# A change to a kernel

A Trainium2 kernel in Tile. Each change is traced through the code before it is run; then its result is given, and at the end why.

## The reference

~~~python
import math
import jax, jax.numpy as jnp
from jax import lax
import numpy as np
D_MODEL = 1024
BATCH = 1
SEQ = 1024
DEPTH = 2
GRID_W = 64
NUM_MIXERS = 2
HEAD_DIM = 64
MIX_WIDTH = D_MODEL
A_HEADS = MIX_WIDTH // HEAD_DIM
A_WIN_ROWS = 8
A_WIN_COLS = 16
B_Q_HEADS = MIX_WIDTH // HEAD_DIM
B_KV_HEADS = 4
B_QBLK = 128
ROPE_THETA = 10000.0
ROPE_SECTION = HEAD_DIM // 2
PLE_DIM = 256
NORM_EPS = 1e-6
kernel_name = "hybrid_natten_gqa_axial_rope_encoder"
def rms_norm(x, g):
    xf = x.astype(jnp.float32)
    y = xf * lax.rsqrt(jnp.mean(xf * xf, axis=-1, keepdims=True) + NORM_EPS)
    return (y * g.astype(jnp.float32)).astype(x.dtype)
def _na_indices(rows):
    win_r = min(A_WIN_ROWS, rows)
    win_c = A_WIN_COLS
    r = np.arange(rows)
    c = np.arange(GRID_W)
    rs = np.clip(r - win_r // 2, 0, rows - win_r)
    cs = np.clip(c - win_c // 2, 0, GRID_W - win_c)
    key_r = rs[:, None] + np.arange(win_r)[None, :]
    key_c = cs[:, None] + np.arange(win_c)[None, :]
    idx = key_r[:, None, :, None] * GRID_W + key_c[None, :, None, :]
    idx = idx.reshape(rows, GRID_W, win_r * win_c).astype(np.int32)
    dr = (key_r - r[:, None] + (A_WIN_ROWS - 1)).astype(np.int32)
    dc = (key_c - c[:, None] + (A_WIN_COLS - 1)).astype(np.int32)
    return idx, dr, dc
def mixer_a(h, w_in, rpb, w_out):
    b, s, _ = h.shape
    rows = s // GRID_W
    idx_np, dr, dc = _na_indices(rows)
    nk = idx_np.shape[-1]
    proj = h @ w_in
    q, k, v, gate = jnp.split(proj, 4, axis=-1)
    to_heads = lambda t: t.reshape(b, s, A_HEADS, HEAD_DIM).transpose(0, 2, 1, 3)
    q, k, v = to_heads(q), to_heads(k), to_heads(v)
    bias = rpb[:, dr[:, None, :, None], dc[None, :, None, :]]
    bias = bias.reshape(A_HEADS, rows, GRID_W, nk).transpose(1, 0, 2, 3)
    q_blk = q.reshape(b, A_HEADS, rows, GRID_W, HEAD_DIM).transpose(2, 0, 1, 3, 4)
    idx = jnp.asarray(idx_np)
    scale = 1.0 / math.sqrt(HEAD_DIM)
    def row_block(args):
        qb, ib, bb = args
        flat = ib.reshape(-1)
        kg = jnp.take(k, flat, axis=2).reshape(b, A_HEADS, GRID_W, nk, HEAD_DIM)
        vg = jnp.take(v, flat, axis=2).reshape(b, A_HEADS, GRID_W, nk, HEAD_DIM)
        sc = jnp.einsum('bhqd,bhqnd->bhqn', qb, kg).astype(jnp.float32) * scale
        sc = sc + bb.astype(jnp.float32)[None]
        pr = jax.nn.softmax(sc, axis=-1).astype(vg.dtype)
        return jnp.einsum('bhqn,bhqnd->bhqd', pr, vg)
    o = lax.map(row_block, (q_blk, idx, bias))
    o = o.transpose(1, 0, 3, 2, 4).reshape(b, s, MIX_WIDTH)
    return (o * jax.nn.silu(gate)) @ w_out
def _axial_rope(seq):
    t = jnp.arange(seq)
    row = (t // GRID_W).astype(jnp.float32)
    col = (t % GRID_W).astype(jnp.float32)
    n_freq = ROPE_SECTION // 2
    inv = jnp.power(ROPE_THETA, -jnp.arange(n_freq, dtype=jnp.float32) * 2.0 / ROPE_SECTION)
    ang_r = row[:, None] * inv[None, :]
    ang_c = col[:, None] * inv[None, :]
    return jnp.cos(ang_r), jnp.sin(ang_r), jnp.cos(ang_c), jnp.sin(ang_c)
def _rotate(x, cos, sin):
    x1, x2 = jnp.split(x, 2, axis=-1)
    return jnp.concatenate([x1 * cos - x2 * sin, x2 * cos + x1 * sin], axis=-1)
def _apply_axial_rope(x, tabs):
    cos_r, sin_r, cos_c, sin_c = tabs
    xf = x.astype(jnp.float32)
    xr = _rotate(xf[..., :ROPE_SECTION], cos_r, sin_r)
    xc = _rotate(xf[..., ROPE_SECTION:], cos_c, sin_c)
    return jnp.concatenate([xr, xc], axis=-1).astype(x.dtype)
def mixer_b(h, w_in, q_norm_g, k_norm_g, w_out):
    b, s, _ = h.shape
    group = B_Q_HEADS // B_KV_HEADS
    kv_w = B_KV_HEADS * HEAD_DIM
    proj = h @ w_in
    q, k, v, gate = jnp.split(proj, [MIX_WIDTH, MIX_WIDTH + kv_w, MIX_WIDTH + 2 * kv_w], axis=-1)
    q = rms_norm(q.reshape(b, s, B_Q_HEADS, HEAD_DIM), q_norm_g).transpose(0, 2, 1, 3)
    k = rms_norm(k.reshape(b, s, B_KV_HEADS, HEAD_DIM), k_norm_g).transpose(0, 2, 1, 3)
    v = v.reshape(b, s, B_KV_HEADS, HEAD_DIM).transpose(0, 2, 1, 3)
    tabs = _axial_rope(s)
    q = _apply_axial_rope(q, tabs)
    k = _apply_axial_rope(k, tabs)
    nb = s // B_QBLK
    q_blk = q.reshape(b, B_KV_HEADS, group, nb, B_QBLK, HEAD_DIM).transpose(3, 0, 1, 2, 4, 5)
    scale = 1.0 / math.sqrt(HEAD_DIM)
    def q_block(qb):
        sc = jnp.einsum('bkgqd,bksd->bkgqs', qb, k).astype(jnp.float32) * scale
        pr = jax.nn.softmax(sc, axis=-1).astype(v.dtype)
        return jnp.einsum('bkgqs,bksd->bkgqd', pr, v)
    o = lax.map(q_block, q_blk)
    o = o.transpose(1, 0, 4, 2, 3, 5).reshape(b, s, MIX_WIDTH)
    return (o * jax.nn.silu(gate)) @ w_out
def setup_inputs(seed: int = 0) -> dict:
    key = jax.random.key(seed)
    ks = jax.random.split(key, 16)
    n_a = (DEPTH + NUM_MIXERS - 1) // NUM_MIXERS
    n_b = DEPTH // NUM_MIXERS
    kv_w = B_KV_HEADS * HEAD_DIM
    b_in_w = 2 * MIX_WIDTH + 2 * kv_w
    nrm = lambda k, shape, fan: jax.random.normal(k, shape, jnp.float32) * (fan ** -0.5)
    gain = lambda k, shape: 1.0 + 0.05 * jax.random.normal(k, shape, jnp.float32)
    return {
        "x": jax.random.normal(ks[0], (BATCH, SEQ, D_MODEL), jnp.float32),
        "p": jax.random.normal(ks[1], (DEPTH, BATCH, SEQ, PLE_DIM), jnp.float32),
        "norm_g": gain(ks[2], (DEPTH, D_MODEL)),
        "a_w_in": nrm(ks[3], (n_a, D_MODEL, 4 * MIX_WIDTH), D_MODEL),
        "a_rpb": 0.1 * jax.random.normal(ks[4], (n_a, A_HEADS, 2 * A_WIN_ROWS - 1, 2 * A_WIN_COLS - 1), jnp.float32),
        "a_w_out": nrm(ks[5], (n_a, MIX_WIDTH, D_MODEL), MIX_WIDTH),
        "b_w_in": nrm(ks[6], (n_b, D_MODEL, b_in_w), D_MODEL),
        "b_q_norm": gain(ks[7], (n_b, HEAD_DIM)),
        "b_k_norm": gain(ks[8], (n_b, HEAD_DIM)),
        "b_w_out": nrm(ks[9], (n_b, MIX_WIDTH, D_MODEL), MIX_WIDTH),
        "ple_norm_g": gain(ks[10], (DEPTH, D_MODEL)),
        "ple_w_gate": nrm(ks[11], (DEPTH, D_MODEL, D_MODEL), D_MODEL),
        "ple_w_proj": nrm(ks[12], (DEPTH, PLE_DIM, D_MODEL), PLE_DIM),
        "final_norm_g": gain(ks[13], (D_MODEL,)),
    }
def reference(x, p, norm_g, a_w_in, a_rpb, a_w_out, b_w_in, b_q_norm, b_k_norm,
              b_w_out, ple_norm_g, ple_w_gate, ple_w_proj, final_norm_g):
    for i in range(DEPTH):
        h = rms_norm(x, norm_g[i])
        j = i // NUM_MIXERS
        if i % NUM_MIXERS == 0:
            y = mixer_a(h, a_w_in[j], a_rpb[j], a_w_out[j])
        else:
            y = mixer_b(h, b_w_in[j], b_q_norm[j], b_k_norm[j], b_w_out[j])
        x = x + y
        g = jax.nn.sigmoid(rms_norm(x, ple_norm_g[i]) @ ple_w_gate[i])
        x = x + g * (p[i] @ ple_w_proj[i])
    return rms_norm(x, final_norm_g)
_drawn_inputs = setup_inputs
def setup_inputs(seed=0):
    import zlib
    import numpy as np
    out = dict(_drawn_inputs(seed))
    spreads = {}
    factors = {'norm_g': 7.064, 'a_rpb': 8.0, 'b_q_norm': 8.0, 'b_k_norm': 8.0, 'ple_norm_g': 122.44}
    for name, (base, spread) in spreads.items():
        noise = np.random.default_rng([zlib.crc32(name.encode()), seed]).standard_normal(out[name].shape)
        drawn = base * np.exp(spread * noise) if base else spread * noise
        out[name] = __import__('jax').numpy.asarray(drawn.astype(out[name].dtype))
    for name, factor in factors.items():
        out[name] = (out[name] * factor).astype(out[name].dtype)
    return out
~~~

## The kernel

This version passes the check below. Parts that the changes do not touch are left out, as marked.

~~~python
import math
from contextlib import ExitStack
import numpy as np
import concourse.bass as bass
import concourse.tile as tile
from concourse import mybir
from concourse._compat import with_exitstack
from concourse.masks import make_identity
F32 = mybir.dt.float32
F32R = mybir.dt.float32r
BF16 = mybir.dt.bfloat16
I32 = mybir.dt.int32
AF = mybir.ActivationFunctionType
ALU = mybir.AluOpType
AX = mybir.AxisListType
PSUM = bass.MemoryType.PSUM
DRAM = bass.MemoryType.DRAM
NT = 8
KC = 8
D = 1024
HD = 64
NH = 16
EPS = 1e-6
BIG = 1e30
POOL1 = 4
POOL2 = 4
# ... lines 27 to 32 stand in the diff
        names += [("av", q, u) for u in range(2)]
    names += [("aqk", h) for h in range(16)]
    names += [("ag", p) for p in range(8)]
    for g in range(4):
        names += [("bq", g, u) for u in range(2)]
    for i in range(2):
        names += [("bkv", i, u) for u in range(2)]
    names += [("bg", p) for p in range(8)]
    for l in range(2):
        for hf in range(2):
# ... lines 43 to 52 left out
def lay_out(inp):
    g = {k: np.asarray(v) for k, v in inp.items()}
    W = np.empty((len(UNIT), 128, 1024), np.float32)
    def put(keys, cols, per):
        blk = cols.reshape(cols.shape[0] // 128, 128, -1).transpose(1, 0, 2)
        for u, key in enumerate(keys):
            W[UNIT[key]] = blk[:, u * per:(u + 1) * per].reshape(128, -1)
# ... lines 60 to 66 left out
    bq, bk, bv, bg = bw[:, :1024], bw[:, 1024:1280], bw[:, 1280:1536], bw[:, 1536:]
# ... lines 68 to 77 left out
        for hf in range(2):
# ... lines 79 to 90 left out
    rs = np.clip(r - 4, 0, 8)
# ... lines 92 to 112 left out
def trunk(ctx, tc, x, wts, rpb, gains, hgains, mask, rope, out):
# ... lines 114 to 116 left out
    wp1 = ctx.enter_context(tc.tile_pool(name="wp1", bufs=POOL1))
# ... lines 118 to 129 left out
    class Weights:
        def __init__(self):
            self.q = []
            self.staged = 0
            self.split = 0
            self.st = {}
            self.live = {0: 0, 1: 0, 2: 0, 3: 0}
            self.cap = {0: 99, 1: POOL1, 2: 0, 3: 0}
            self.alloc = {1: lambda: [wp1.tile([128, 1024], F32R, name=f"w{c}1") for c in "hl"]}
            self.clock = 0
            self.tiles = {}
            self.hold = None
            self.free_ht = False
            self.age = 3
            self.lag = 3
            self.last = -9
# ... lines 146 to 160 left out
        def pump(self, force=False):
            self.clock += 1
            self.stage(force)
            if self.split >= self.staged:
                return
            key, pid = self.q[self.split]
            if self.live[pid] >= self.cap[pid] or not (force or self.clock - self.st[key][1] >= self.age):
                return
            s, _ = self.st.pop(key)
            if key[0] == "y":
                t = key[2]
                s = s[:, :896].rearrange("p (k c) -> p k c", c=128)
                act.activation(HTh[:, t, 0:7], s, AF.Copy)
                dve.tensor_tensor(HTl[:, t, 0:7], s, HTh[:, t, 0:7], ALU.subtract)
                self.tiles[key] = (None, None, 0)
            else:
                hi, lo = self.alloc[pid]()
                act.activation(hi, s, AF.Copy)
                pool.tensor_tensor(lo, s, hi, ALU.subtract)
                self.tiles[key] = (hi, lo, pid)
                self.live[pid] += 1
            self.split += 1
            self.last = self.clock
# ... lines 184 to 193 left out
    WQ = Weights()
    WQ.hold = ("bg", 0)
    q = WQ.q
    q += [(("av", 0, 0), 1), (("av", 0, 1), 1), (("aqk", 0), 1)]
    for h in range(16):
        if h % 2 == 0:
            q.append((("ag", h // 2), 1))
        if h < 15:
            q.append((("aqk", h + 1), 1))
# ... lines 203 to 214 left out
    q += [(("bkv", 0, 0), 1), (("bkv", 0, 1), 1), (("bq", 0, 0), 1), (("bq", 0, 1), 1), (("bg", 0), 1)]
    for gi in range(4):
        if gi > 0:
            q.append((("bg", 2 * gi), 1))
        if gi == 1:
            q += [(("bkv", 1, u), 1) for u in range(2)]
        if gi < 3:
# ... lines 222 to 249 stand in the diff
        spent = done = 0.0
# ... lines 251 to 257 stand in the diff
                d = dense.pop(0)
                d[0]()
                spent += d[1]
                if d[2]:
# ... lines 262 to 268 stand in the diff
        st = {}
        items = []
        for k0, k1 in chunks(KC, kstep):
            def f(k0=k0, k1=k1):
                if k0 == 0:
                    st["ps"] = alloc()
                wh, wl = WQ.get(key)
                rh = HTh[:, 4 * hf:4 * hf + 4]
                rl = HTl[:, 4 * hf:4 * hf + 4]
                for k in range(k0, k1):
                    c = slice(k * 128, (k + 1) * 128)
                    split3(st["ps"], wh[:, c], wl[:, c], rh[:, :, k, :], rl[:, :, k, :], k == 0, k == KC - 1)
                if k1 == KC:
                    if release:
                        WQ.done(*release)
                    evac(st["ps"])
            items.append((f, 650.0 * (k1 - k0), k1 == KC))
        return items
    def proj_N(keys, t, ncol, alloc, evac, release=(), kstep=4):
        st = {}
        items = []
        per = 1024 // ncol
        nk = per * len(keys)
        for k0, k1 in chunks(nk, kstep):
            def f(k0=k0, k1=k1):
                if k0 == 0:
                    st["ps"] = alloc()
                for k in range(k0, k1):
                    wh, wl = WQ.get(keys[k // per])
                    c = slice((k % per) * ncol, (k % per + 1) * ncol)
                    split3(st["ps"], HTh[:, t, k, :], HTl[:, t, k, :], wh[:, c], wl[:, c], k == 0, k == nk - 1)
                if k1 == nk:
                    if release:
                        WQ.done(*release)
                    evac(st["ps"])
            items.append((f, 3 * (ncol / 2.4 + 3) * (k1 - k0), k1 == nk))
        return items
# ... lines 306 to 311 left out
    def norms(sb, stat, n, xns, xts, gt, eng):
        wk = sb.tile([128, 8], F32, name="wkn", bufs=2)
        dve.tensor_scalar(stat[:, 2:2 + n], stat[:, 0:n], 1.0 / D, EPS, op0=ALU.mult, op1=ALU.add)
        rsqrt(stat[:, 4:4 + n], stat[:, 2:2 + n], wk)
        for i in range(n):
            r = stat[:, 4 + i:5 + i]
            if eng[i]:
                dve.scalar_tensor_tensor(xns[i], xts[i], r, gt, op0=ALU.mult, op1=ALU.mult)
            else:
                act.activation(xns[i], xts[i], AF.Copy, scale=r)
                pool.tensor_tensor(xns[i], xns[i], gt, ALU.mult)
    def to_ht(pt, t, xn, cs=(0, 1)):
        for c in cs:
# ... lines 325 to 327 left out
            act.activation(HTh[:, t, 4 * c:4 * c + 4], ps, AF.Copy)
            dve.tensor_tensor(HTl[:, t, 4 * c:4 * c + 4], ps, HTh[:, t, 4 * c:4 * c + 4], ALU.subtract)
    def head_end(sb, h, hf, rs, Ops, ylive, layer, gg):
        pair = h // 2
        b = (h % 2) * 64
        if h % 2 == 0:
            Y = sb.tile([128, 512], F32, name="Y", bufs=2)
            rb = sb.tile([128, 512], F32, name="rb", bufs=2)
            ylive[pair, hf] = (Y, rb)
        Y, rb = ylive[pair, hf]
        rinv = sb.tile([128, 4], F32, name="rinv", bufs=2)
        dve.reciprocal(rinv, rs)
# ... lines 340 to 348 stand in the diff
        del ylive[pair, hf]
        def fin_last():
            dve.tensor_tensor(Y, Y, G, ALU.mult)
            dve.tensor_tensor(Y, Y, rb, ALU.mult)
            y3 = Y.rearrange("p (t c) -> p t c", t=4)
            ts = slice(4 * hf, 4 * hf + 4)
            act.activation(HTh[:, ts, 7, :], y3, AF.Copy)
            dve.tensor_tensor(HTl[:, ts, 7, :], y3, HTh[:, ts, 7, :], ALU.subtract)
        def fin():
            pool.tensor_tensor(Y, Y, G, ALU.mult)
            pool.tensor_tensor(Y, Y, rb, ALU.mult)
            sync.dma_start(yD[layer][4 * hf:4 * hf + 4, :, pair, :].rearrange("t p c -> p t c"),
                           Y.rearrange("p (t c) -> p t c", t=4))
        return fin_last if pair == 7 else fin
    def gate_items(key, pair, hf, alloc, sb, gg):
        def evac(ps):
            th = sb.tile([128, 512], F32, name="th", bufs=2)
# ... lines 366 to 374 stand in the diff
        for hf in range(2):
            for t in range(NT):
                def f(hf=hf, t=t):
                    ps = alloc()
                    wh, wl = WQ.get(("pp", l, hf))
                    for u in range(2):
                        ph, pl = WQ.get(("pt", l, u))
                        c = slice(u * 512, (u + 1) * 512)
                        s = slice(t * 128, (t + 1) * 128)
                        split3(ps, ph[:, s], pl[:, s], wh[:, c], wl[:, c], u == 0, u == 1)
                    o = sb.tile([128, 512], F32, name="th", bufs=2)
                    act.activation(o, ps, AF.Copy)
                    act.dma_start(ppD[l][t, :, hf * 512:(hf + 1) * 512], o)
                    if t == NT - 1:
                        WQ.done(("pp", l, hf))
                        if hf == 1:
# ... lines 391 to 411 stand in the diff
            one = es.enter_context(tc.tile_pool(name="aone", bufs=1))
            pd = es.enter_context(tc.tile_pool(name="apd", bufs=2, space=PSUM))
            psS = es.enter_context(tc.tile_pool(name="aps", bufs=2, space=PSUM))
            psT = es.enter_context(tc.tile_pool(name="apt", bufs=2, space=PSUM))
            psO = es.enter_context(tc.tile_pool(name="apo", bufs=2, space=PSUM))
            V = one.tile([128, NT, 4, 128], F32R, name="V")
            PTh = one.tile([128, NT * 3, 128], F32R, name="PTh")
            PTl = one.tile([128, NT * 3, 128], F32R, name="PTl")
            MK = one.tile([128, 5, 128], F32, name="MK")
            def dalloc():
# ... lines 422 to 424 left out
            gg, ylive = {}, {}
            QS, KA, KB, TB, RS, SP, OP = {}, {}, {}, {}, {}, {}, {}
            later = Later()
            def v_items(qd, t):
                keys = [("av", qd, 0), ("av", qd, 1)]
                def evac(ps):
                    v = ps.rearrange("p (h d) -> p h d", h=4)
                    act.activation(V[:, t, :, 0:64], v, AF.Copy)
                    dve.tensor_tensor(V[:, t, :, 64:128], v, V[:, t, :, 0:64], ALU.subtract)
                return [d[0] for d in proj_N(keys, t, 256, valloc, evac, release=keys if t == NT - 1 else ())]
            def qk_evac(h, hf):
                def evac(ps):
# ... lines 437 to 441 left out
                    lo, hi = slice(0, 64), slice(64, 128)
# ... lines 443 to 465 left out
            def f_S(h, j):
                k0, k1 = near(j)
                n = (k1 - k0 + 1) * 128
                ps = psS.tile([128, 512], F32, name="s")
                qt = QS[h][:, j * 128:(j + 1) * 128]
                ks = slice(k0 * 128, (k1 + 1) * 128)
                mm(ps[:, :n], qt, KA[h][:, ks], True, False)
                mm(ps[:, :n], qt, KB[h][:, ks], False, True)
                if j == 0:
                    RS[h] = sb.tile([128, 8], F32, name="rs", bufs=3)
                    tb = TB[h][:, 2:5:2]
                elif j == NT - 1:
                    tb = TB[h][:, 0:3:2]
                else:
                    tb = TB[h][:, 1:4]
                sp = sb.tile([128, 384], F32, name="sp", bufs=3)
                mn = sb.tile([128, 1], F32, name="mn", bufs=3)
                dve.tensor_tensor_reduce(out=sp[:, :n].rearrange("p (k c) -> p k c", c=128),
                                         in0=ps[:, :n].rearrange("p (k c) -> p k c", c=128), in1=tb,
                                         scale=1.0, scalar=1e38, op0=ALU.add, op1=ALU.min, accum_out=mn)
                SP[h, j] = (sp, mn)
            def f_E(h, j):
                k0, k1 = near(j)
                n = (k1 - k0 + 1) * 128
                sp, mn = SP[h, j]
                act.activation(sp[:, :n], sp[:, :n], AF.Exp, bias=mn, scale=-1.0, accum_out=RS[h][:, j:j + 1])
# ... lines 492 to 523 left out
            with ExitStack() as e2:
                ini = e2.enter_context(tc.tile_pool(name="ini", bufs=1))
                X, ss, wk = {}, {}, {}
# ... lines 527 to 530 left out
                wk = ini.tile([128, 24], F32, name="wki")
                def load(t):
                    X[t] = ini.tile([128, D], F32, name="X", bufs=7)
# ... lines 534 to 539 left out
                def scale(t):
# ... lines 541 to 566 left out
                vs = [v_items(0, t) for t in range(NT)]
# ... lines 568 to 593 left out
            sb = es.enter_context(tc.tile_pool(name="asb", bufs=2))
            WQ.alloc[3] = lambda: [qkp.tile([128, 1024], F32R, name=n) for n in ("KA", "KB")]
# ... lines 596 to 601 left out
            steps = [(h, j) for h in range(NH) for j in range(NT)]
# ... lines 603 to 607 left out
            for h in range(NH):
                att = []
                for j in range(NT):
                    n = h * NT + j
                    def head(h=h, j=j):
                        later.tick()
                        if j == 1 and h + 1 < NH:
                            table(h + 1)
                    att.append((head, CA[0]))
                    att.append((lambda h=h, j=j: f_T(h, j), CA[1]))
                    if n + 1 < len(steps):
                        att.append((lambda n=n: f_E(*steps[n + 1]), CA[2]))
                    if n + 2 < len(steps):
                        att.append((lambda n=n: f_S(*steps[n + 2]), CA[3]))
                    if n >= 2:
                        att += av_and_v(*steps[n - 2])
                    if h == 14 and j == 7:
                        att.append((open3, 0.0))
                if h == NH - 1:
                    att += [(lambda: f_AV(NH - 1, NT - 2), CA[4]), (lambda: f_AV(NH - 1, NT - 1), CA[4])]
                dense = []
                if h < NH - 1:
                    dense += qk_items(h + 1)
                p = h // 2
                if h < 14:
                    dense += gate_items("ag", p, h % 2, dalloc, sb, gg)
                elif h == 14:
                    dense += gate_items("ag", 7, 0, dalloc, sb, gg) + gate_items("ag", 7, 1, dalloc, sb, gg)
                else:
# ... lines 637 to 647 stand in the diff
            sb = es.enter_context(tc.tile_pool(name="bsb", bufs=2))
            pd = es.enter_context(tc.tile_pool(name="bpd", bufs=1, space=PSUM))
            psS = es.enter_context(tc.tile_pool(name="bps", bufs=2, space=PSUM))
            psT = es.enter_context(tc.tile_pool(name="bpt", bufs=2, space=PSUM))
            psO = es.enter_context(tc.tile_pool(name="bpo", bufs=1, space=PSUM))
            PTh = one.tile([128, NT, 256], F32R, name="PTh")
            PTl = one.tile([128, NT, 256], F32R, name="PTl")
            def dalloc():
                return pd.tile([128, 512], F32, name="d")
            gg, ylive = {}, {}
            KA, KB, V, QT, QST, P, RS, OP = {}, {}, {}, {}, {}, {}, {}, {}
            later = Later()
            pro = [False, 0]
            def qalloc():
                pro[1] += 1
                if pro[0] and pro[1] % 2:
                    return psO.tile([128, 512], F32, name="o")[:, :256]
# ... lines 665 to 694 stand in the diff
                eng.tensor_tensor(r3, r3, rs[:, :, None].to_broadcast([128, nh, 64]), ALU.mult)
            def q_items(g, eng):
                keys = [("bq", g, 0), ("bq", g, 1)]
                items = []
                st = {}
                for t in range(NT):
# ... lines 701 to 717 stand in the diff
                for t in range(4):
# ... lines 719 to 731 stand in the diff
                st = {}
                for t in range(NT):
                    def evac(ps, t=t):
                        if t == 0:
                            st["raw"] = qtp.tile([128, NT, 128], F32, name="qt")
                            for j in range(2):
# ... lines 738 to 761 stand in the diff
            def q_stack(pair, hf):
                g = pair // 2
                ps = psT.tile([128, 4, 128], F32, name="t")
                c = slice((pair % 2) * 128, (pair % 2) * 128 + 128)
                for t in range(4):
                    pe.transpose(ps[:, t], QT[g, hf][:, t, c], ident)
                raw = sb.tile([128, 512], F32, name="th")
                act.activation(raw, ps.rearrange("p t c -> p (t c)"), AF.Copy)
                for j in range(2):
# ... lines 771 to 777 stand in the diff
            WQ.alloc[3] = lambda: [kp.tile([128, 1024], F32R, name=n) for n in ("KA", "KB")]
            steps = [(2 * p + j, hf, t) for p in range(8) for hf in range(2) for j in range(2) for t in range(4)]
            def f_S(h, hf, t):
                g = h // 4
                ps = psS.tile([128, 1024], F32, name="s")
                qt = QST[h, hf][:, t * 128:(t + 1) * 128]
                for kk, kt in enumerate((KA[g], KB[g])):
                    for c in range(2):
                        mm(ps[:, c * 512:(c + 1) * 512], qt, kt[:, c * 512:(c + 1) * 512], kk == 0, kk == 1)
                if t == 0:
                    RS[h, hf] = sb.tile([128, 4], F32, name="rs", bufs=3)
                mn = sb.tile([128, 1], F32, name="mn", bufs=3)
                dve.tensor_reduce(mn, ps, axis=AX.X, op=ALU.min)
                P[h, hf, t] = (ps, mn)
            def f_E(h, hf, t):
                ps, mn = P[h, hf, t]
                p = sb.tile([128, 1024], F32, name="P")
                act.activation(p, ps, AF.Exp, bias=mn, scale=-1.0, accum_out=RS[h, hf][:, t:t + 1])
                P[h, hf, t] = p
            def f_T(h, hf, t):
                p = P.pop((h, hf, t))
                c = slice((t % 2) * 128, (t % 2) * 128 + 128)
                for b in range(2):
# ... lines 801 to 805 left out
                    act.activation(PTh[:, ks, c], ps, AF.Copy)
                    dve.tensor_tensor(PTl[:, ks, c], ps, PTh[:, ks, c], ALU.subtract)
            def f_AV(h, hf, t):
# ... lines 809 to 812 left out
                    v = V[h // 4][:, k]
                    mm(o, v, PTh[:, k], t == 1 and k == 0, False)
                    mm(o, v, PTl[:, k], False, t == 3 and k == NT - 1)
                if t == 3:
                    fin = head_end(sb, h, hf, RS[h, hf], OP.pop((h, hf)), ylive, 1, gg)
                    if fin:
                        later.add(3, fin)
# ... lines 820 to 838 stand in the diff
                for n in range(32 * g, 32 * g + 32):
                    h, hf, t = steps[n]
                    att.append((later.tick, CB[0]))
                    if n >= 2 and n % 2 == 0:
                        att.append((lambda n=n: f_AV(*steps[n - 1]), CB[1]))
                    att.append((lambda n=n: f_T(*steps[n]), CB[2]))
                    if n + 1 < len(steps):
                        att.append((lambda n=n: f_E(*steps[n + 1]), CB[3]))
                    if n + 2 < len(steps):
                        att.append((lambda n=n: f_S(*steps[n + 2]), CB[4]))
                    if h % 2 == 1 and t == 0 and n + 4 < len(steps):
                        hn, fn, _ = steps[n + 4]
                        att.append((lambda hn=hn, fn=fn: q_stack(hn // 2, fn), 0.0))
                    if n == 116:
                        att.append((free_ht, 0.0))
                if g == 3:
                    att.append((lambda: f_AV(*steps[-1]), CB[1]))
                def gates(p):
                    return [i for hf in range(2) for i in gate_items("bg", p, hf, dalloc, sb, gg)]
                dense = []
                if g > 0:
                    dense += gates(2 * g)
                if g == 1:
                    dense += kv_items(1, pool)
                if g < 3:
                    qi = q_items(g + 1, pool)
                    dense += qi[:len(qi) // 2] + gates(2 * g + 1) + qi[len(qi) // 2:]
                else:
                    WQ.free_ht = False
# ... lines 868 to 873 stand in the diff
        with ExitStack() as es:
            one = es.enter_context(tc.tile_pool(name="done", bufs=1))
            sb = es.enter_context(tc.tile_pool(name="dsb", bufs=2))
            ps_d = es.enter_context(tc.tile_pool(name="dps", bufs=4, space=PSUM))
            ps_t = es.enter_context(tc.tile_pool(name="dpt", bufs=4, space=PSUM))
            wp2 = es.enter_context(tc.tile_pool(name=f"wp2{l}", bufs=POOL2))
            X = [one.tile([128, D], F32, name=f"X{t}") for t in range(NT)]
            WQ.alloc[2] = lambda: [wp2.tile([128, 1024], F32R, name=f"w{c}2") for c in "hl"]
            WQ.cap[2] = POOL2
            for t in range(NT):
                WQ.get(("y", l, t))
            for u in range(4):
                WQ.get(("out", l, 0, u))
            xs = x if l == 0 else xD
            for t in range(NT):
                sync.dma_start(X[t], xs[t])
# ... lines 890 to 892 left out
            def alloc():
                return ps_d.tile([128, 512], F32, name="d")
# ... lines 895 to 903 left out
            for kind in ("out", "ple"):
                for hf in range(2):
                    cs = slice(hf * 512, (hf + 1) * 512)
                    keys = [(kind, l, hf, u) for u in range(4)]
                    parts = []
                    for t in range(NT):
                        def evac(ps, t=t):
# ... lines 911 to 914 left out
                            th = sb.tile([128, 512], F32, name="th")
# ... lines 916 to 918 left out
                        parts.append([d[0] for d in proj_N(keys, t, 512, alloc, evac, kstep=4,
                                                           release=keys if t == NT - 1 else ())])
# ... lines 921 to 944 left out
                            stat = sb.tile([128, 8], F32, name="ss", bufs=3)
# ... lines 946 to 987 left out
def kernel(**inputs):
# ... lines 989 to 992 left out
    aps = [nc.dram_tensor(f"in_{n}", arrays[n].shape, mybir.dt.from_np(arrays[n].dtype), kind="ExternalInput").ap()
           for n in NAMES]
    aps.append(nc.dram_tensor("out", (NT, 128, D), F32, kind="ExternalOutput").ap())
# ... lines 996 to 999 left out
~~~

## The check

Each version is built for the chip and then run in the instruction-level simulator with its race detector on. The run must end, and the outputs must be finite and agree with the reference within bounds. A version can fail by a data race, a semaphore race, a deadlock, NaN or inf, wrong values, a read of memory that it has not written, or a refusal by the build. The simulator fills memory that was never written with NaN and refuses most reads of bytes that still belong to an earlier tile. Tile gives a tile its slot at its first write; tiles of one tag take their slots in the order in which the code first writes them, while other ready work may be reordered; a deadlock over slots is found when the kernel is built.

## Change 1, to the kernel above

~~~diff
--- before.py
+++ after.py
@@ -27,6 +27,8 @@
 ROOM = 0.0
 CA = (1.0, 1.0, 1.0, 1.0, 1.0)
 CB = (1.0, 1.0, 1.0, 1.0, 1.0)
+GP = 1
+DG, DR, DQ, DM, DY, NP = 2, 2, 2, 1, 1, 4
 def weight_units():
     names = []
     for q in range(4):
@@ -222,28 +224,52 @@
             q += [(("bq", gi + 1, u), 1) for u in range(2)]
         q.append((("bg", 2 * gi + 1), 1))
     tail_units(1)
+    class Later:
+        def __init__(self):
+            self.l = []
+        def add(self, n, f):
+            self.l.append([n, f])
+        def tick(self):
+            for e in list(self.l):
+                e[0] -= 1
+                if e[0] <= 0:
+                    self.l.remove(e)
+                    e[1]()
+        def flush(self):
+            for e in self.l:
+                e[1]()
+            self.l = []
+    post = Later()
     def mm(ps, a, b, first, last):
         pe.matmul(ps, a, b, start=first, stop=last, skip_group_check=True)
     def split3(ps, ah, al, bh, bl, first, last):
         mm(ps, ah, bh, first, False)
         mm(ps, ah, bl, False, False)
         mm(ps, al, bh, False, last)
-    def rsqrt(dst, ms, wk):
+    def rsqrt_ops(dst, ms, wk):
         n = dst.shape[1]
         mi = ms.bitcast(I32)
         y, a, h = wk[:, 0:n], wk[:, n:2 * n], wk[:, 2 * n:3 * n]
         yi = y.bitcast(I32)
-        dve.tensor_scalar(yi, mi, 1, None, op0=ALU.logical_shift_right)
-        dve.tensor_scalar(yi, yi, -1, 0x5F3759DF, op0=ALU.mult, op1=ALU.add)
-        dve.tensor_scalar(h, ms, -0.5, None, op0=ALU.mult)
+        ops = [lambda: dve.tensor_scalar(yi, mi, 1, None, op0=ALU.logical_shift_right),
+               lambda: dve.tensor_scalar(yi, yi, -1, 0x5F3759DF, op0=ALU.mult, op1=ALU.add),
+               lambda: dve.tensor_scalar(h, ms, -0.5, None, op0=ALU.mult)]
         for i in range(3):
-            dve.tensor_tensor(a, y, y, ALU.mult)
-            dve.tensor_tensor(a, a, h, ALU.mult)
-            dve.scalar_tensor_tensor(dst if i == 2 else y, a, 1.5, y, op0=ALU.add, op1=ALU.mult)
+            to = dst if i == 2 else y
+            ops += [lambda: dve.tensor_tensor(a, y, y, ALU.mult),
+                    lambda: dve.tensor_tensor(a, a, h, ALU.mult),
+                    lambda to=to: dve.scalar_tensor_tensor(to, a, 1.5, y, op0=ALU.add, op1=ALU.mult)]
+        return ops
+    def rsqrt(dst, ms, wk):
+        for f in rsqrt_ops(dst, ms, wk):
+            f()
+    def pulse():
+        WQ.pump()
+        post.tick()
     def mix(att, dense, lead=0, room=0.0):
         for f, _, _ in dense[:lead]:
             f()
-            WQ.pump()
+            pulse()
         dense = list(dense[lead:])
         total = sum(d[1] for d in dense)
         span = sum(c for _, c in att)
@@ -251,7 +277,7 @@
         since = 1e9
         for f, c in att:
             f()
-            WQ.pump()
+            pulse()
             done += c
             since += c
             while dense and since >= room and spent < total * done / span - 1e-6:
@@ -262,7 +288,7 @@
                     since = 0.0
         for d in dense:
             d[0]()
-            WQ.pump()
+            pulse()
     def chunks(n, size):
         return [(i, min(i + size, n)) for i in range(0, n, size)]
     def proj_T(key, hf, alloc, evac, release=(), kstep=2):
@@ -340,9 +366,9 @@
         rD = dram.tile([4, 128], F32, name="rD", bufs=4)
         sync.dma_start(rD.rearrange("j p -> p j"), rinv)
         sync.dma_start(rb[b:b + 64], bass.AP(tensor=rD.tensor, offset=rD.offset, ap=[[0, 64], [1, 512]]))
-        T = sb.tile([128, 512], F32, name="th", bufs=2)
-        act.activation(T[0:64], Ops[64:128], AF.Copy, scale=0.5)
-        dve.scalar_tensor_tensor(Y[b:b + 64], Ops[0:64], 0.5, T[0:64], op0=ALU.mult, op1=ALU.add)
+        yh = Y[b:b + 64]
+        act.activation(yh, Ops[64:128], AF.Copy, scale=0.5)
+        post.add(DY, lambda: dve.scalar_tensor_tensor(yh, Ops[0:64], 0.5, yh, op0=ALU.mult, op1=ALU.add))
         if h % 2 == 0:
             return None
         G = gg.pop((pair, hf))
@@ -366,9 +392,14 @@
             G = sb.tile([128, 512], F32, name="G", bufs=3)
             act.activation(G, ps, AF.Copy)
             act.activation(th, G, AF.Tanh, scale=0.5)
-            pool.tensor_tensor(th, th, G, ALU.mult)
-            pool.tensor_tensor(G, th, G, ALU.add)
             gg[pair, hf] = G
+            def fold():
+                if GP:
+                    pool.tensor_tensor(th, th, G, ALU.mult)
+                    pool.tensor_tensor(G, th, G, ALU.add)
+                else:
+                    dve.scalar_tensor_tensor(G, th, 1.0, G, op0=ALU.add, op1=ALU.mult)
+            post.add(0 if GP else DG, fold)
         return proj_T((key, pair), hf, alloc, evac, release=[(key, pair)] if hf else ())
     def pp_items(l, alloc, sb):
         items = []
@@ -391,21 +422,6 @@
                             WQ.done(("pt", l, 0), ("pt", l, 1))
                 items.append((f, 1300.0, True))
         return items
-    class Later:
-        def __init__(self):
-            self.l = []
-        def add(self, n, f):
-            self.l.append([n, f])
-        def tick(self):
-            for e in list(self.l):
-                e[0] -= 1
-                if e[0] <= 0:
-                    self.l.remove(e)
-                    e[1]()
-        def flush(self):
-            for e in self.l:
-                e[1]()
-            self.l = []
     def mixer_a():
         with ExitStack() as es:
             qkp = es.enter_context(tc.tile_pool(name="qkp", bufs=2))
@@ -637,11 +653,12 @@
                     WQ.free_ht = True
                     dense += pp_items(0, dalloc, sb)
                 mix(att, dense, 4 if h == 0 else 0)
+            post.flush()
             later.flush()
             WQ.cap[3] = 0
     def mixer_b(pend):
         with ExitStack() as es:
-            qtp = es.enter_context(tc.tile_pool(name="qtp", bufs=4))
+            qtp = es.enter_context(tc.tile_pool(name="qtp", bufs=3))
             vp = es.enter_context(tc.tile_pool(name="vp", bufs=3))
             kp = es.enter_context(tc.tile_pool(name="kp", bufs=3))
             one = es.enter_context(tc.tile_pool(name="bone", bufs=1))
@@ -665,30 +682,40 @@
                 return pd.tile([128, 512], F32, name="d")[:, :256]
             def rope_in(dst, raw, tab, eng):
                 nh = raw.shape[1] // 64
-                t1 = sb.tile([128, 256], F32, name="t1", bufs=1)[:, :nh * 64]
                 t2 = sb.tile([128, 256], F32, name="t2", bufs=1)[:, :nh * 64]
                 def v(a):
                     return a.rearrange("p (h g s f) -> p h g s f", h=nh, g=2, s=2)
                 def tb(i, s):
                     w = tab[:, i].rearrange("p (g s f) -> p g s f", g=2, s=2)[:, None, :, s]
                     return w.to_broadcast([128, nh, 2, 16])
-                eng.tensor_tensor(t1.rearrange("p (h d) -> p h d", h=nh), raw.rearrange("p (h d) -> p h d", h=nh),
-                                  tab[:, 0][:, None].to_broadcast([128, nh, 64]), ALU.mult)
                 for s in range(2):
                     eng.tensor_tensor(v(t2)[:, :, :, s], v(raw)[:, :, :, 1 - s], tb(1, s), ALU.mult)
-                eng.tensor_tensor(dst, t1, t2, ALU.add)
+                eng.tensor_tensor(dst.rearrange("p (h d) -> p h d", h=nh), raw.rearrange("p (h d) -> p h d", h=nh),
+                                  tab[:, 0][:, None].to_broadcast([128, nh, 64]), ALU.mult)
+                eng.tensor_tensor(dst, dst, t2, ALU.add)
             def load_tab(kind, t):
-                tab = sb.tile([128, 2, 64], F32, name="tab", bufs=1)
+                tab = sb.tile([128, 2, 64], F32, name="tab", bufs=2)
                 sync.dma_start(tab, ropeD[kind, t])
                 return tab
             def sumsq(ps, nh, ss):
-                t1 = sb.tile([128, 256], F32, name="t2", bufs=1)[:, :nh * 64]
+                t1 = sb.tile([128, 256], F32, name="t1", bufs=1)[:, :nh * 64]
                 act.activation(t1, ps, AF.Square)
-                dve.reduce_sum(ss, t1.rearrange("p (h d) -> p h d", h=nh), axis=AX.X)
-            def finish_norm(raw, ss, n, eng):
-                wk = sb.tile([128, 48], F32, name="wk", bufs=1)
-                dve.tensor_scalar(ss, ss, 1.0 / HD, EPS, op0=ALU.mult, op1=ALU.add)
-                rsqrt(ss, ss, wk)
+                return lambda: dve.reduce_sum(ss, t1.rearrange("p (h d) -> p h d", h=nh), axis=AX.X)
+            def normed(t):
+                n = 4 if pro[0] else 8
+                return range(t + 1 - n, t + 1) if (t + 1) % n == 0 else ()
+            def finish_norm(ss, tiles, eng):
+                wk = sb.tile([128, 96], F32, name="wk", bufs=1)
+                ops = [lambda: dve.tensor_scalar(ss, ss, 1.0 / HD, EPS, op0=ALU.mult, op1=ALU.add)]
+                ops += rsqrt_ops(ss, ss, wk)
+                per = -(-len(ops) // (2 if pro[0] else NP))
+                at = DR
+                for i in range(0, len(ops), per):
+                    post.add(at, lambda i=i: [f() for f in ops[i:i + per]])
+                    at += 1
+                for raw, rs in tiles:
+                    post.add(at, lambda raw=raw, rs=rs: scale_tile(raw, rs, eng))
+                    at += 0 if pro[0] else 1
             def scale_tile(raw, rs, eng):
                 nh = rs.shape[1]
                 r3 = raw.rearrange("p (h d) -> p h d", h=nh)
@@ -701,17 +728,24 @@
                     def evac(ps, t=t):
                         if t % 4 == 0:
                             QT[g, t // 4] = qtp.tile([128, 4, 256], F32, name="qt")
-                            st["ss"] = sb.tile([128, 16], F32, name="ss")
-                        tab = load_tab(0, t)
+                        if t == 0:
+                            st["ss"] = sb.tile([128, 32], F32, name="ss")
+                        tab = st.pop("tab")
                         raw = QT[g, t // 4][:, t % 4]
                         act.activation(raw, ps, AF.Copy)
-                        sumsq(raw, 4, st["ss"][:, 4 * (t % 4):4 * (t % 4) + 4])
-                        rope_in(raw, raw, tab, eng)
-                        if t % 4 == 3:
-                            finish_norm(None, st["ss"], 16, eng)
-                            for i in range(4):
-                                scale_tile(QT[g, t // 4][:, i], st["ss"][:, 4 * i:4 * i + 4], eng)
-                    items += proj_N(keys, t, 256, qalloc, evac, release=keys if t == NT - 1 else ())
+                        red = sumsq(raw, 4, st["ss"][:, 4 * t:4 * t + 4])
+                        def rot():
+                            red()
+                            rope_in(raw, raw, tab, eng)
+                        post.add(DR, rot)
+                        us = normed(t)
+                        if us:
+                            finish_norm(st["ss"][:, 4 * us[0]:4 * t + 4],
+                                        [(QT[g, u // 4][:, u % 4], st["ss"][:, 4 * u:4 * u + 4]) for u in us], eng)
+                    def alloc(t=t):
+                        st["tab"] = load_tab(0, t)
+                        return qalloc()
+                    items += proj_N(keys, t, 256, alloc, evac, release=keys if t == NT - 1 else ())
                 return items
             def k_stack(i, raw, hf):
                 ps = psT.tile([128, 4, 128], F32, name="t")
@@ -719,13 +753,17 @@
                     pe.transpose(ps[:, t], raw[:, 4 * hf + t], ident)
                 s = slice(hf * 512, (hf + 1) * 512)
                 pf = ps.rearrange("p t c -> p (t c)")
+                kr = sb.tile([128, 512], F32, name="th")
+                act.activation(kr, pf, AF.Copy)
                 for j in range(2):
                     own, oth = slice(64 * j, 64 * j + 64), slice(64 - 64 * j, 128 - 64 * j)
                     ka, kb = KA[2 * i + j], KB[2 * i + j]
-                    act.activation(ka[own, s], pf[own], AF.Copy)
-                    act.activation(ka[oth, s], pf[own], AF.Copy)
-                    dve.tensor_tensor(kb[own, s], pf[own], ka[own, s], ALU.subtract)
-                    dve.tensor_copy(kb[oth, s], kb[own, s])
+                    act.activation(ka[own, s], kr[own], AF.Copy)
+                    act.activation(ka[oth, s], kr[own], AF.Copy)
+                    def lo(own=own, oth=oth, ka=ka, kb=kb):
+                        dve.tensor_tensor(kb[own, s], kr[own], ka[own, s], ALU.subtract)
+                        dve.tensor_tensor(kb[oth, s], kr[own], ka[own, s], ALU.subtract)
+                    post.add(DQ + j, lo)
             def kv_items(i, eng):
                 keys = [("bkv", i, 0), ("bkv", i, 1)]
                 items = []
@@ -738,24 +776,32 @@
                                 V[2 * i + j] = vp.tile([128, NT, 128], F32R, name="V")
                                 KA[2 * i + j] = kp.tile([128, 1024], F32R, name="KA")
                                 KB[2 * i + j] = kp.tile([128, 1024], F32R, name="KB")
-                        if t % 4 == 0:
-                            st["ss"] = sb.tile([128, 8], F32, name="ss")
-                        tab = load_tab(1, t)
+                            st["ss"] = sb.tile([128, 32], F32, name="ss")[:, :16]
+                        tab = st.pop("tab")
                         raw = st["raw"]
                         kv = sb.tile([128, 512], F32, name="th")[:, :256]
                         act.activation(kv, ps, AF.Copy)
-                        sumsq(kv[:, :128], 2, st["ss"][:, 2 * (t % 4):2 * (t % 4) + 2])
+                        red = sumsq(kv[:, :128], 2, st["ss"][:, 2 * t:2 * t + 2])
+                        vs = []
                         for j in range(2):
                             v = V[2 * i + j][:, t]
                             c = kv[:, 128 + 64 * j:192 + 64 * j]
                             act.activation(v[:, :64], c, AF.Copy)
-                            eng.tensor_tensor(v[:, 64:], c, v[:, :64], ALU.subtract)
-                        rope_in(raw[:, t], kv[:, :128], tab, eng)
-                        if t % 4 == 3:
-                            finish_norm(None, st["ss"], 8, eng)
-                            for u in range(4):
-                                scale_tile(raw[:, t - 3 + u], st["ss"][:, 2 * u:2 * u + 2], eng)
-                    items += proj_N(keys, t, 256, qalloc, evac, release=keys if t == NT - 1 else ())
+                            vs.append((v, c))
+                        def rot():
+                            red()
+                            rope_in(raw[:, t], kv[:, :128], tab, eng)
+                            for v, c in vs:
+                                eng.tensor_tensor(v[:, 64:], c, v[:, :64], ALU.subtract)
+                        post.add(DR, rot)
+                        us = normed(t)
+                        if us:
+                            finish_norm(st["ss"][:, 2 * us[0]:2 * t + 2],
+                                        [(raw[:, u], st["ss"][:, 2 * u:2 * u + 2]) for u in us], eng)
+                    def alloc(t=t):
+                        st["tab"] = load_tab(1, t)
+                        return qalloc()
+                    items += proj_N(keys, t, 256, alloc, evac, release=keys if t == NT - 1 else ())
                 for hf in range(2):
                     items.append((lambda hf=hf: k_stack(i, st["raw"], hf), 450.0, False))
                 return items
@@ -771,7 +817,7 @@
                     own, oth = slice(64 * j, 64 * j + 64), slice(64 - 64 * j, 128 - 64 * j)
                     qs = sb.tile([128, 512], F32R, name="QS", bufs=3)
                     act.activation(qs[own], raw[own], AF.Copy)
-                    dve.tensor_tensor(qs[oth], raw[own], qs[own], ALU.subtract)
+                    post.add(DQ, lambda qs=qs, own=own, oth=oth: dve.tensor_tensor(qs[oth], raw[own], qs[own], ALU.subtract))
                     QST[2 * pair + j, hf] = qs
             def free_ht():
                 WQ.free_ht = True
@@ -820,19 +866,18 @@
             pro[0] = True
             kv, qi = kv_items(0, dve), q_items(0, dve)
             glue = lambda f: (f, 0.0, False)
-            pre = kv[:-2] + qi[:6] + kv[-2:-1] + qi[6:10] + kv[-1:] + qi[10:12]
-            pre += [glue(lambda: q_stack(0, 0)), glue(lambda: f_S(*steps[0])), glue(lambda: f_E(*steps[0])),
-                    glue(lambda: f_S(*steps[1]))]
-            pre += qi[12:]
-            for hf in range(2):
-                pre += gate_items("bg", 0, hf, dalloc, sb, gg)
+            pre = kv[:-2] + qi[:6] + kv[-2:-1] + qi[6:10] + kv[-1:] + qi[10:14]
+            fill = qi[14:] + [d for hf in range(2) for d in gate_items("bg", 0, hf, dalloc, sb, gg)]
+            pre += [glue(lambda: q_stack(0, 0))] + fill[:3]
+            pre += [glue(lambda: f_S(*steps[0]))] + fill[3:4] + [glue(lambda: f_E(*steps[0]))] + fill[4:5]
+            pre += [glue(lambda: f_S(*steps[1]))] + fill[5:]
             for i, d in enumerate(pre):
                 if i >= 2 and i % 2 == 0 and pend:
                     to_ht(psT, *pend.pop(0))
                 if not pend:
                     WQ.hold = None
                 d[0]()
-                WQ.pump()
+                pulse()
             pro[0] = False
             for g in range(4):
                 att = []
@@ -868,6 +913,7 @@
                     WQ.cap[3] = 2
                     dense += gates(2 * g + 1) + pp_items(1, dalloc, sb)
                 mix(att, dense, room=ROOM)
+            post.flush()
             later.flush()
             WQ.cap[3] = 0
     def dense_phase(l):
~~~

### Trace

1. Hunks in order.
- Constants: GP=1, DR=2, DQ=2, DY=1, NP=4.
- `Later` moves up; new queue `post`; `rsqrt_ops` returns lambdas; `pulse()` = pump plus `post.tick()` in `mix`.
- `head_end`: tag "th" tile T removed; ACT writes `Y[b:b+64]`, the DVE add is deferred by 1.
- `gate_items`: the Pool fold is deferred with count 0.
- `post.flush()` before `later.flush()` in both mixers; `qtp` bufs 4 to 3.
- `rope_in`: t1 removed, op order changed; "tab" bufs 2; `sumsq` on tag "t1" bufs 1, its reduce deferred.
- `finish_norm`: "wk" [128,96], deferred chunks; `normed` groups 4 tiles (prologue) or 8.
- `q_items`, `kv_items`: "ss" 32 wide, tab loaded in `alloc`, `rot` deferred by 2.
- `k_stack`: staging `kr` on "th", deferred `lo`; `q_stack`: deferred subtract.
- Prologue list `pre` reordered.

2. `post` timing. An entry added with n during item i is decremented by the pulse after i, so it is traced after item i+n-1; n=0 and n=1 both fire after i. Tile derives dependences from trace order, so a consumer traced before a deferred writer reads the old contents.

3. `head_end`. `f_AV` adds the DVE op with DY=1; the pulse right after that att item fires it, ahead of `fin` (three `later` ticks on in `mixer_b`) and of the next `psO` tile. New operands at b=64: `Ops[0:64]` in PSUM at partition 0, `yh` in SBUF at 64; one PSUM input and one SBUF input, so no two-SBUF-input mismatch. The gate fold fires at the pulse following its evac, before any `fin` reads G.

4. `rope_in` in place (`dst` = `raw`). Both t2 halves read `raw` first, then `dst = raw*cos`, then `dst += t2`: the result equals the old one. `red()` reads t1, squared from unrotated `raw` by ACT earlier in trace order. t1 has one slot: evac t at item 2t+1, `rot` after item 2t+2, next Square at 2t+3. Closed by that count. `tab` t is read after item 2t+2, when tab t+1 has been loaded: two live, `bufs=2`.

5. `k_stack`, `dve.tensor_tensor(kb[oth, s], kr[own], ka[own, s], ...)`: both SBUF inputs start at `own`; only the output is shifted. The Trainium skill's page VectorE: DVE Perf Modes states that the back end compares the start partitions of the SBUF inputs; these agree.

6. Prologue by index. `proj_N` has per=4, nk=8, kstep=4: two items per tile. kv has 16+2 items, qi has 16. `pre`: 0-15 kv; 16-21 qi[0:6]; 22 k_stack hf0; 23-26 qi[6:10]; 27 k_stack hf1; 28-31 qi[10:14]; 32 q_stack; 33-35 fill; 36 f_S; 37 fill; 38 f_E; 40 f_S.
- kv t=7 evac at 15: 13 ops, per=7, chunks at 2 and 3, scales at 4, all traced after item 18, before 22.
- wk needs 3n columns: n=16 gives 48, n=32 gives 96, which fits.
- q t=3 evac at 24: scales after 27, before q_stack at 32. q t=7 evac at 34: scales after 37.
- q_stack's subtracts fire after 33, `lo` of hf1 after 28 and 29; f_S at 36 follows both.
- "qt" slots: raw, QT[0,0], QT[0,1] are three; QT[1,0] takes raw's slot after k_stack hf1. The prologue is sound.

7. Steady `q_stack`. At h odd, t=0, step n, it is the last att item, except at n=116, where `free_ht` follows it. The subtracts fire after `later.tick` of n+1 (at n=116 after `free_ht`). The order holds.

8. Steady kv, g=1. `dense` = gates(2) 8 items, kv 18, qi halves 16, gates(3) 8: `kstep=2` gives 4 items of 1300 per gate half. A proj_N item costs 3*(256/2.4+3)*4 = 1316. Total = 16*1300 + 32*1316 + 900 = 63812. att has 128 + 16 `f_AV` + 4 q_stack of cost 0, so span = 144 and one att item buys 443.1. With room 0, a dense item runs when `spent < total*done/span`. The printed inner loop shows no pulse, so ticks come from att items only. Line 262 is not printed in full; the diff context shows only `since = 0.0` there.

9. Timeline of that group.
- kv t=7 evac item (index 23) starts at spent = 10400+15*1316 = 30140, so done > 68.02, done = 69.
- k_stack hf0 starts at spent 31456: done > 70.99, done = 71.
- k_stack hf1 at spent 31906: 443.1*72 = 31906, not strictly below, so done = 73.
- Each pair of steps costs 9 and done = 63 closes the 14th step, so no zero-cost item falls in 69-73.
- `finish_norm` with `pro[0]` false: per = ceil(13/4) = 4, chunks at 2, 3, 4, 5, scales at 6 to 13.
- The evac runs after the pulse at done 69. Count 2 fires at the pulse of done 71, which precedes the `while` there. Chunks fire at 71-74 and scales at 75-82.

10. Is K normalised when `k_stack` transposes it? `pe.transpose(ps[:, t], raw[:, 4*hf+t], ident)` is traced at done 71 for tiles 0-3 and at 73 for tiles 4-7. `normed` returns all eight tiles only at t=7, so no `scale_tile` precedes 75. Tile orders each scale after the transposes as write-after-read. KA and KB of kv heads 2 and 3 hold rotated but unnormalised K. Are the bytes written? `rot` for t=7 was added before the chunks with count 2 and fires at 71, ahead of hf1 at 73; tiles 0-6 are earlier. No unwritten read arises. Softmax subtracts the row extreme through `mn`, so values stay finite. With `norm_g` scaled by 7.064, raw K has rms near 7, so scores of heads 8-15 are about seven times too large.

11. Slots in g=1. "qt": QT[1,0], QT[1,1], then raw. Raw's first write comes near done 27 and needs a free slot: QT[0,1] was last read by q_stack at n=20 of group 0, so it is free. QT[2,0] is first written after kv, near done 76-79, step 48 or 49; QT[1,0] is last read by q_stack(3,0) at n=44. QT[2,1] arrives near done 120 and raw is released at 82. For g=0, QT[1,1] needs QT[0,0], last read at n=12, long before. "th": kv's reader `rot` fires within two pulses, dense spacing is about three, and the gate's th is freed at once. `kr` hf0 at 71 is read at 73 and 74, and hf1's at 73 takes the other slot once kv7's `rot` is done. "ss": kv's is read until 82 while q's is written from 79, which two slots allow. No cycle is seen.

12. q scales at the group end. The last qi item starts near done 142, so the scales land up to 13 pulses on, about step 2 or 3 of the next group. q_stack(2(g+1),0) is traced at n=32g+28, inside group g, where done is about 126+. It reads QT[g+1,0], rotated but scaled only after t=7. Q is therefore unnormalised there as well, written yet wrong; at g=0 this comes first.

13. Weighing. No build refusal, slot cycle or unwritten read follows from the printed lines. Steps 10 and 12 give two trace-order faults, certain on every schedule: K of groups 2-3 and the first Q half of later groups skip the RMS scale. The output is expected finite and wrong. A slot deadlock or space overflow in unprinted lines remains a lesser possibility.

Verdict before the run: it gives wrong values (chance of passing: 4 in 100).

### Result

The version gave wrong values.

~~~text
output 0 (1, 1024, 1024): relative error 4.462e-01 (under 2e-2 is asked for); farthest at (0, 137, 618): 0.787514865398407 for -2.2932076454162598
~~~

## Trying a fix

Steps 10 and 12 found it: kv heads 2 and 3 are transposed before `scale_tile`, and each later group's first Q half before its own. Output 0, finite but 4.462e-01 off against 2e-2, farthest at (0, 137, 618), fits unscaled scores.

~~~diff
--- before.py
+++ after.py
@@ -703,5 +703,5 @@
                 return lambda: dve.reduce_sum(ss, t1.rearrange("p (h d) -> p h d", h=nh), axis=AX.X)
             def normed(t):
-                n = 4 if pro[0] else 8
+                n = 4
                 return range(t + 1 - n, t + 1) if (t + 1) % n == 0 else ()
             def finish_norm(ss, tiles, eng):
@@ -905,8 +905,10 @@
                     dense += gates(2 * g)
                 if g == 1:
-                    dense += kv_items(1, pool)
+                    kv = kv_items(1, pool)
+                    dense += kv[:-2]
                 if g < 3:
                     qi = q_items(g + 1, pool)
-                    dense += qi[:len(qi) // 2] + gates(2 * g + 1) + qi[len(qi) // 2:]
+                    ks = kv[-2:] if g == 1 else []
+                    dense += qi[:4] + ks + qi[4:len(qi) // 2] + gates(2 * g + 1) + qi[len(qi) // 2:]
                 else:
                     WQ.free_ht = False
~~~

Groups of four scale Q tiles 0-3 long before n=32g+28, and tiles 4-7 before the next group's n+4 stack. K tiles 4-7 finish at done 78; the moved stacks run at 83 and 84, clear of the `q_stack` calls at 59 and 95 that share tag "th". Raw K still frees before QT[2,1]. The single "wk" slot is reused only after its chunks. The risk is a second fault that the wrong scores hid. Chance of passing: 85 in 100.

The patched version passed the check.

The run confirms that the patched version agrees within the bounds; it was not run on a chip. The patch cures the fault by going back to groups of four after the prologue, which Q needed, and by moving the K stacks; for K the move to done 83 was enough, since eight tiles end at 82. No run tested either part alone. "each later group's first Q half" is too wide: the half's second head pair is transposed after its scales.

## Why change 1 failed

Tile derives dependences from trace order, so a reader traced before a deferred writer takes the old bytes. The case turns on `n = 4 if pro[0] else 8`, which outside the prologue holds back every scale until t=7, and on `post`, which moves it later still. Before the change `finish_norm` and `scale_tile` ran inline at `t % 4 == 3`, ahead of both readers. A chip would run the same order and give the same wrong values (not run).

The trace in hindsight. Steps 10 and 12 decided it. Step 9 holds: 10400+16·1316+450 = 31906 equals 63812·72/144, a tie that the `- 1e-6` in the `while` test refuses, so 73 stands. Step 8's total holds too: 20800+42112+900 = 63812. Step 8 is false in "Line 262 is not printed in full": that line is `since = 0.0`, and all of `mix` is printed. Step 11 is one pulse late where it has q's "ss" written from 79: the evac of t=0 runs at done 76 and its `red` at 78, which two slots still allow. Step 13 overstates the Q fault: only the first head pair of `QT[g+1, 0]` is transposed unscaled, since the second pair's `q_stack`, at step 12 of the next group, follows the scales. The pass of the patched version settles the doubts on slot deadlock and space for its own order; the failing version ran to wrong values, so neither stopped it.

To carry over. When writers are moved into a deferred queue with tick counts, count for each reader of the tile the ticks between the enqueue and the reader's own trace point, in the steady loop as well as the prologue. A reader traced first gets the tile's earlier contents; here they were written but unfinished, and no race was reported.
